# A change to a kernel

A Trainium2 kernel in raw Bass. Each change is traced through the code before it is run; then its result is given, and at the end why.

## The inputs

From the reference program:

~~~python
D_MODEL = 1024
BATCH = 1
SEQ = 256
DEPTH = 2
GRID_W = 64
CTX_LEN = 256
N_MIXERS = 2
N_ATTN_LAYERS = (DEPTH + N_MIXERS - 1) // N_MIXERS
N_RET_LAYERS = DEPTH // N_MIXERS
HEAD_DIM = 64
N_HEADS = D_MODEL // HEAD_DIM
N_KV_HEADS = N_HEADS // 4
GQA_GROUP = N_HEADS // N_KV_HEADS
WINDOW = 128
ATTN_BLOCK = 128
ATTN_PROJ = (N_HEADS + 2 * N_KV_HEADS) * HEAD_DIM
RET_HEADS = D_MODEL // 256
RET_QK_DIM = D_MODEL // RET_HEADS
RET_V_DIM = 2 * D_MODEL // RET_HEADS
RET_VWIDTH = 2 * D_MODEL
RET_CHUNK = 128
RET_PROJ = 2 * D_MODEL + 2 * RET_VWIDTH
D_FF = -(-8 * D_MODEL // (3 * 256)) * 256
ROPE_BASE = 10000.0
EPS = 1e-6
NEG_INF = -1e30
CHUNK = 64
WIN_CHUNKS = WINDOW // CHUNK
BAND = (WIN_CHUNKS + 1) * CHUNK
ATTN_WIDTH = D_MODEL // 2
N_Q_HEADS = ATTN_WIDTH // HEAD_DIM
N_KV_HEADS_2 = N_Q_HEADS // 4
KV_WIDTH = N_KV_HEADS_2 * HEAD_DIM
LRU_WIDTH = D_MODEL
LRU_BLOCKS = 16
LRU_BLOCK = LRU_WIDTH // LRU_BLOCKS
CONV_WIDTH = 4
LRU_C = 8.0
N_MEM = 256
def setup_inputs(seed=0):
    out = dict(first_inputs(seed))
    for name, value in second_inputs(seed + 1).items():
        if name != "x":
            out[name + "_2"] = value
    return out
def setup_inputs(seed=0):
    import zlib
    import numpy as np
    out = dict(_drawn_inputs(seed))
    spreads = {}
    factors = {'norm1_g': 6.348,
     'norm2_g': 5.336,
     'attn_q_norm': 8.0,
     'attn_k_norm': 8.0,
     'attn_sink': 8.0,
     'ret_gn_g': 8.0,
     'gate_bias_2': 3.754,
     'attn_sinks_2': 200.0,
     'lru_ba_2': 64.0,
     'lru_bx_2': 200.0,
     'mem_norm_2': 8.0,
     'ffn1_norm_2': 8.0,
     'w_attn_out_2': 12.498,
     'conv_w_2': 7.709,
     'conv_b_2': 64.0,
     'lru_wa_2': 8.0,
     'lru_wx_2': 24.435,
     'lru_lambda_2': 8.0,
     'ffn2_norm_2': 8.0,
     'w_lru_out_2': 2.852}
    for name, (base, spread) in spreads.items():
        noise = np.random.default_rng([zlib.crc32(name.encode()), seed]).standard_normal(out[name].shape)
        drawn = base * np.exp(spread * noise) if base else spread * noise
        out[name] = jnp.asarray(drawn.astype(out[name].dtype))
    for name, factor in factors.items():
        out[name] = (out[name] * factor).astype(out[name].dtype)
    return out
~~~

## The kernel

This version passes the check below. Parts that the changes do not touch are left out, as marked.

~~~python
from contextlib import ExitStack
import numpy as np
import concourse.bass as bass
from concourse import mybir
F32 = mybir.dt.float32
F32R = mybir.dt.float32r
ALU = mybir.AluOpType
ACT = mybir.ActivationFunctionType
P = 128
D = 1024
DC = D // P
S = 256
FF = 2816
FC = FF // P
COLS = 256
# ... lines 16 to 65 left out
class Job:
# ... lines 67 to 80 left out
    def done(self, l=None):
        return self.taken(l, self.iters - 1, self.per - 1)
# ... lines 83 to 93 left out
SECOND = ["gua", "dna", "memk", "memv", "xr", "yr", "q", "kvlru", "gates", "cq", "lru_out", "attn_out",
          "mem_out", "w_out", "gub", "dnb"]
def plan():
    two = lambda n: columns(DC, n)
    jobs = {
# ... lines 99 to 102 left out
        "gates": two(3 * D), "kvlru": Job([4, 4, 2, 2], [1, 1, 2, 2, 3, 3], 1), "q": two(512), "cq": two(512),
# ... lines 104 to 155 left out
def build(nc, a, out, const_at):
    J = JOBS
    st = ExitStack()
    with st:
        def sb(name, shape, dt=F32, on=st):
            return on.enter_context(nc.sbuf_tensor(name, shape, dt))
        def sem(name):
            return st.enter_context(nc.semaphore(name))
# ... lines 164 to 221 left out
        (gates, gy, XR, XC, R, GI, k_d, v_2, km, vm, probs2, probs_t2, bias2) = arena(
            ("gates", [P, 24, S], F32), ("gy", [P, DC, S], F32), ("XR", [P, DC, S + 4], F32), ("XC", [P, DC, S], F32),
            ("R", [P, DC, S], F32), ("GI", [P, DC, S], F32), ("k_d", [P, 2, S], F32),
            ("v_2", [P, 2, P], F32), ("km", [P, MH, S], F32), ("vm", [P, 2, 512], F32), ("probs2", [P, 4, S], F32),
            ("probs_t2", [P, 2, 2, S], F32), ("bias2", [P, 2, 2 * S], F32))
# ... lines 227 to 239 left out
        acc = st.enter_context(nc.psum_tensor("acc", [P, 2, 2, 512], F32))
        wk = st.enter_context(nc.psum_tensor("wk", [P, 4, 512], F32))
        sc_ps = [wk[:, 0], wk[:, 1]]
        pt_ps = [wk[:, 2], acc[:, 0, 1]]
        o_ps = [wk[:, 3], acc[:, 1, 1]]
        ro_ps = [[wk[:, 2], wk[:, 3]], [acc[:, 1, 0], acc[:, 1, 1]]]
        ry_ps = [[acc[:, 0, 0], acc[:, 0, 1]]] * (RH - 1) + [[wk[:, 0], wk[:, 1]]]
# ... lines 247 to 249 left out
        units_used = sem("units_used")
        acc_free = sem("acc_free")
# ... lines 252 to 272 left out
        swp_ok, rot_ok, rope_ok = sem("swp_ok"), sem("rot_ok"), sem("rope_ok")
        dx_in, dx_e, dc_e, d_ok, rs_ok, rp_ok, ro_ok = [sem(k) for k in ("dx_in", "dx_e", "dc_e", "d_ok", "rs_ok", "rp_ok", "ro_ok")]
        dx_a, bn_ok, mv_ok, gs_ok, gr_ok, y_ok, yt_ok, z_ok, zh_ok, z_done = [sem(k) for k in (
            "dx_a", "bn_ok", "mv_ok", "gs_ok", "gr_ok", "y_ok", "yt_ok", "z_ok", "zh_ok", "z_done")]
        sums_ok = sem("sums_ok")
        cur_ok, conv_ok, xch_ok, xc_ok, zero_ok = [sem(k) for k in ("cur_ok", "conv_ok", "xch_ok", "xc_ok", "zero_ok")]
        e2_ok, cl_ok, mu_ok, gx_ok, b_ok, scan_ok, lru_ok, lruh_ok, lru_done = [sem(k) for k in (
            "e2_ok", "cl_ok", "mu_ok", "gx_ok", "b_ok", "scan_ok", "lru_ok", "lruh_ok", "lru_done")]
        vt_ok, v2_ok, bias_ok = sem("vt_ok"), sem("v2_ok"), sem("bias_ok")
        sum2_ok, mg_ok, mgh_ok, mg_done = [sem(k) for k in ("sum2_ok", "mg_ok", "mgh_ok", "mg_done")]
        soft_ok, pad_ok, z_part = [sem(k) for k in ("soft_ok", "pad_ok", "z_part")]
        fin_t, stored = sem("fin_t"), sem("stored")
        fin_ok = [sem("fin_ok_0"), sem("fin_ok_1")]
        def const(name):
            o, n = const_at[name]
            return a["shape_constants"][:, o:o + n]
        def chunks(w, k0, nk):
            return w[k0 * P:(k0 + nk) * P, :].rearrange("(k p) n -> p k n", p=P)
        def groups_first():
            gs = []
            for h in range(HEADS):
                for ctx in range(2):
                    half = slice(64 * (h % 2), 64 * (h % 2) + 64)
                    keys = slice(S, 2 * S) if ctx else slice(0, 2 * S)
                    tiles = range(2, 4) if ctx else range(4)
                    gs.append(dict(
                        q=[qk[half, h // 2, ctx * S + r * P:ctx * S + (r + 1) * P] for r in range(2)],
                        k=k_dup[half, h // GROUP, keys], nk=keys.stop - keys.start,
                        mask=[window[:, r, keys] for r in range(2)], sink=sinks[:, h:h + 1], scale=HD ** -0.5,
                        v=[v_tok[:, t, 64 * (h // GROUP):64 * (h // GROUP) + 64] for t in tiles],
                        out=o_ps[h // 2 % 2][half, ctx * S:(ctx + 1) * S], pair=h // 2, last=(h % 2 and ctx),
                        probs=probs, probs_t=probs_t, acc=o_ps[h // 2 % 2][:, 0:2 * S],
                        hi=h_hi[:, h // 2, :], lo=h_lo[:, h // 2, :]))
            return gs
        def groups_window():
            gs = []
            for h in range(WH):
                half = slice(64 * (h % 2), 64 * (h % 2) + 64)
                gs.append(dict(
                    q=[q_2[half, h // 2, r * P:(r + 1) * P] for r in range(2)], k=k_d[half, h // 4, :], nk=S,
                    mask=[bias2[:, h % 2, r * S:(r + 1) * S] for r in range(2)], bias=True, sink=sink_l[:, h:h + 1],
                    scale=HD ** -0.5, v=[v_2[:, t, 64 * (h // 4):64 * (h // 4) + 64] for t in range(2)],
                    out=o_ps[h // 2 % 2][half, 0:S], pair=h // 2, last=h % 2, probs=probs2, probs_t=probs_t2,
                    acc=o_ps[h // 2 % 2][:, 0:S], hi=h_hi[:, h // 2, 0:S], lo=h_lo[:, h // 2, 0:S]))
            return gs
        def groups_memory():
            gs = []
            for h in range(MH):
                gs.append(dict(
                    q=[cq_2[:, h, r * P:(r + 1) * P] for r in range(2)], k=km[:, h, :], nk=S, mask=[nomask[:, :]] * 2,
                    sink=None, scale=P ** -0.5, v=[vm[:, t, P * h:P * h + P] for t in range(2)],
                    out=o_ps[h % 2][:, 0:S], pair=PAIRS_WIN + h, last=True, probs=probs2, probs_t=probs_t2, acc=o_ps[h % 2][:, 0:S],
                    hi=h_hi[:, 4 + h, 0:S], lo=h_lo[:, 4 + h, 0:S]))
            return gs
        def normed_in(n, half):
            return nf if not half else nf_c if isinstance(n, int) else nf_m
        def norm_sums(n, half):
            return wk[:, 2 if half else 3, 0:S]
        def attn_base(which, l):
            if which == "first":
                return 0, 0
            return ITEMS0 + l * (ITEMS_WIN + ITEMS_MEM), PAIRS0 + l * (PAIRS_WIN + PAIRS_MEM)
        T_LAG, N_LAG, O_LAG, H_LAG, L_LAG = 3, 2, 5, 7, 8
        def attn_steps(groups):
# ... lines 337 to 342 stand in the diff
        HEAD_ORDER = [8, 9] + list(range(8))
        fin_ps = [[wk[:, 0], wk[:, 1]], [wk[:, 2], acc[:, 0, 0]]]
        block = st.enter_context(nc.Block())
        @block.sync
        def _(sp):
            def stream(name, src, l=None):
                job = J[name]
                def one(it):
                    for p in range(job.body):
                        sp.wait_ge(lo_done, job.unit(l, it, p) + 1)
                        s = src(l, it, p)
                        slot = raw[:, p % SLOTS]
                        dst = slot[:, 0:s.shape[1], :] if s.shape[2] == COLS else \
                            slot[:, 0:2, :].rearrange("p k n -> p (k n)").rearrange("p (c j) -> p c j", j=64)
                        sp.dma_start(dst, s).then_inc(load[p % SLOTS], 16)
                if job.iters == 1:
                    one(0)
                else:
                    with sp.Fori(0, job.iters) as it:
                        one(it)
            def plain(w, k_chunks, col0=0, n=None):
                per = -(-k_chunks // KCH)
                n = n or w.shape[-1]
                def src(l, it, p):
                    m = w if l is None else w[l]
                    b, u = divmod(p, per)
                    blocks = 2
                    while per * blocks % SLOTS:
                        blocks += 2
                    k0 = u * KCH
                    view = chunks(m, k0, min(KCH, k_chunks - k0))[:, :, col0:col0 + n]
                    wide = view[:, :, bass.ts(it, blocks * COLS)]
                    return wide[:, :, b * COLS:(b + 1) * COLS]
                return src
            def gate_up(gate, up):
                def src(l, it, p):
                    b, u = divmod(p, 2)
                    m = (gate, up)[b] if l is None else (gate, up)[b][l]
                    return chunks(m, u * KCH, KCH)[:, :, bass.ts(it, COLS)]
                return src
            sp.dma_start(ident[:, :], const("ident")).then_inc(in_prm0, 16)
            sp.dma_start(prm_rows[0:96, 0, :], a["ada_b"].rearrange("l (r f) -> (l r) f", f=P)).then_inc(in_prm0, 16)
            sp.dma_start(prm_rows[96:104, 0, :], a["c"].rearrange("l (r f) -> (l r) f", f=P)).then_inc(in_prm0, 16)
            sp.dma_start(prm_rows[104:112, 0, :], a["c_ctx"].rearrange("(r f) -> r f", f=P)).then_inc(in_prm0, 16)
            sp.dma_start(prm_rows[112:128, 0, :], a["norm1_g"].rearrange("l (r f) -> (l r) f", f=P)).then_inc(in_prm0, 16)
            stream("ada0a", plain(a["ada_w"][0], DC, 0, 2 * D))
            wqkv = a["attn_w_qkv"][0]
            stream("q0", plain(wqkv, DC, 0, D))
            stream("kv0", plain(wqkv, DC, D, 512))
            stream("ada0b", plain(a["ada_w"][0], DC, 2 * D, 4 * D))
            stream("ada1", plain(a["ada_w"][1], DC))
            stream("wo0", plain(a["attn_w_o"][0], DC))
            stream("gu0", gate_up(a["ffn_w_in"][0][:, 0:FF], a["ffn_w_in"][0][:, FF:2 * FF]))
            stream("dn0", plain(a["ffn_w_out"][0], FC))
            wr = a["ret_w_qkvg"][0]
            stream("rq", plain(wr, DC, 0, D))
            stream("rk", plain(wr, DC, D, D))
            stream("rv", plain(wr, DC, 2 * D, 2 * D))
            stream("rg", plain(wr, DC, 4 * D, 2 * D))
            stream("rwo", plain(a["ret_w_o"][0], 16))
            stream("gu1", gate_up(a["ffn_w_in"][1][:, 0:FF], a["ffn_w_in"][1][:, FF:2 * FF]))
            stream("dn1", plain(a["ffn_w_out"][1], FC))
            with sp.Fori(0, LAYERS2) as l:
                stream("gua", gate_up(a["ffn1_w_gate_2"], a["ffn1_w_up_2"]), l)
# ... lines 407 to 416 left out
                def kvlru(l, it, p):
# ... lines 418 to 420 left out
                stream("kvlru", kvlru, l)
# ... lines 422 to 434 left out
        def _(pool):
            def tokens(dst, src, s):
                for r in range(2):
                    pool.dma_start(dst[:, r * D:(r + 1) * D], src[0, r * P:(r + 1) * P, :]).then_inc(s, 16)
# ... lines 439 to 469 left out
            pool.wait_ge(acc_free, J["dn0"].done())
# ... lines 471 to 474 left out
            with pool.Fori(0, LAYERS2) as l:
                pool.wait_ge(xch_ok, 1 + l)
                pool.tensor_tensor(h_lo[:, :, S:2 * S], XC[:], h_hi[:, :, S:2 * S], ALU.subtract).then_inc(xc_ok, 1)
                pool.wait_ge(acc_free, J["kvlru"].done(l))
# ... lines 479 to 496 left out
        def _(pe):
# ... lines 498 to 585 left out
            def turn_chunk(name, c, dst):
# ... lines 587 to 589 left out
                return pe.matmul(dst, ada_s[0:4, c * P:(c + 1) * P], sel[0:4, :], start=True, stop=True)
# ... lines 591 to 603 left out
            def norm(n, half, l=None):
                pe.wait_ge(sq_ok, n + 1 if l is None else 3 + l)
                src, dst = normed_in(n, half), norm_sums(n, half)
                for c in range(DC):
                    mm = pe.matmul(dst, ones[:, :], src[:, c, :], start=(c == 0), stop=(c == DC - 1))
                mm.then_inc(ss_ok, 1)
            def turn_in(src, s, banks):
                pe.wait_ge(s, 32)
                for g in range(4):
# ... lines 613 to 616 left out
                    dst = banks[g].rearrange("p (c t) -> p c t", c=2)
                    for c in range(2):
                        for r in range(2):
                            f = r * D + (2 * g + c) * P
                            mm = pe.transpose(dst[:, c, r * P:(r + 1) * P], src[:, f:f + P], ident[:, :])
# ... lines 622 to 663 left out
            def turn_parameters(dst, tiles):
                for t in tiles:
                    n = (P, CUR, CUR, PRM3)[t]
                    mm = pe.transpose(dst[:, t * P:t * P + n], prm_rows[0:n, t, :], ident[0:n, 0:n])
                mm.then_inc(prm_t, 1)
            turn_parameters(wk[:, 3], range(1))
# ... lines 670 to 673 left out
            turn_in(rows, in_x, [wk[:, 0], wk[:, 1], wk[:, 2], acc[:, 0, 1]])
            turn_in(rows_c, in_c, [wk[:, 0], wk[:, 1], wk[:, 2], acc[:, 0, 1]])
# ... lines 676 to 680 left out
            for c in range(12):
                turn_chunk("ada0a", c, wk[:, 0, 2 * c:2 * c + 2])
            norm(0, 0)
            norm(1, 1)
            for c in range(12, 16):
                mm = turn_chunk("ada0a", c, wk[:, 0, 2 * c:2 * c + 2])
# ... lines 687 to 689 left out
            turn_parameters(wk[:, 0], range(1, 4))
            both = slice(0, 2 * S)
            product("q0", tok=both, normed=(0, 8))
            def head_sums(cs):
                pe.wait_ge(in_attn, 96)
                for c in cs:
                    pe.wait_ge(hsq, c + 1)
                    pe.matmul(wk[0:20, 0, :], headsum[:, c, :], sq_b[:, c % 2, :], start=(c == 0), stop=(c == 9)).then_inc(hss, 1)
# ... lines 698 to 700 left out
            part_ps = [wk[:, 3], acc[:, 0, 1]]
            for c in range(11):
                if c < 10:
                    if c >= 2:
                        pe.wait_ge(hn, c - 1)
                    pe.matmul(wk[:, 1 + c % 2, :], headback[0:20, HEAD_ORDER[c], :], sd_b[0:20, 0, :], start=True, stop=True).then_inc(hback, 1)
# ... lines 707 to 715 left out
            pe.wait_ge(acc_free, J["kv0"].done())
# ... lines 717 to 724 left out
            def scores(h):
                pe.wait_ge(rope_ok, 8)
                for kt in range(4):
                    if h and kt % 2 == 0:
                        pe.wait_ge(rp_ok, 2 * (h - 1) + kt // 2 + 1)
                    for d in range(2):
                        mm = pe.matmul(wk[:, kt // 2, (kt % 2) * S:(kt % 2) * S + S], r_k[:, 2 * h + d, kt * P:(kt + 1) * P],
                                       r_q[:, 2 * h + d, :], start=(d == 0), stop=(d == 1))
                    if kt % 2:
                        mm.then_inc(rs_ok, 1)
            def values(h):
                pe.wait_ge(acc_free, J["rv"].done())
                pe.wait_ge(rp_ok, 2 * h + 2)
                if h == 1:
                    pe.wait_ge(acc_free, J["rg"].done())
                for r in range(2):
                    if h >= 2:
                        pe.wait_ge(y_ok, 2 * (h - 2) + r + 1)
                    for kt in range(4):
                        mm = pe.matmul(ro_ps[h % 2][r], r_p[:, kt, r * P:(r + 1) * P], r_v[:, kt, RV * h:RV * (h + 1)],
                                       start=(kt == 0), stop=(kt == 3))
                    mm.then_inc(ro_ok, 1)
            def turn_y(h):
                if h:
                    pe.wait_ge(z_ok, h)
                else:
                    pe.wait_ge(acc_free, J["rg"].done())
                for r in range(2):
                    pe.wait_ge(y_ok, 2 * h + r + 1)
                    for c in range(4):
                        o = ry_ps[h][c // 2][:, (c % 2) * S + r * P:(c % 2) * S + (r + 1) * P]
                        mm = pe.transpose(o, r_y[:, r, c * P:(c + 1) * P], ident[:, :])
                mm.then_inc(yt_ok, 1)
            for h in range(RH):
                scores(h)
                values(h)
                if h:
                    turn_y(h - 1)
            turn_y(RH - 1)
            pe.wait_ge(z_ok, RH - 1)
            product("rwo", hi=z_hi, lo=z_lo, needs=lambda u, b: (z_done, u + 1), squared=True)
            turn_in(rows, in_m, [wk[:, 0], wk[:, 1], wk[:, 2], wk[:, 0]])
            product("gu1", normed=8 * 6)
            product("dn1", hi=hid_hi, lo=hid_lo, needs=lambda u, b: (hid_ok, 11 + min(2 * u + 2, 11)), squared=True)
            mem = slice(S, 2 * S)
            with pe.Fori(0, LAYERS2) as l:
                n0 = NORMS1 + l * 4
                product("gua", l, normed=8 * NORMS1 + l * 32)
                norm(n0 + 1, 1, l)
                product("dna", l, hi=hid_hi, lo=hid_lo, needs=lambda u, b: (hid_ok, 22 + min(2 * u + 2, 11) + l * 22), squared=True)
                product("memk", l, tok=mem, needs=lambda u, b: (h_ok, 8 * (NORMS1 + 2) + l * 32))
                product("memv", l, rows_of=range(2, 4))
                product("xr", l, normed=8 * (NORMS1 + 2) + l * 32)
                product("yr", l)
                product("q", l)
                job = J["kvlru"]
                slot_free(job, l, 0, 0)
                slot_free(job, l, 0, 1)
                for p in range(2):
                    unit_ready(job, l, 0, p)
                    for cb in range(2):
                        for k in range(KCH):
                            for i, (ws, xs) in enumerate(((w_hi, h_hi), (w_hi, h_lo), (w_lo, h_hi))):
                                mm = pe.matmul(acc[:, 1 - cb, 0, 0:S], ws[:, p, k, cb * P:(cb + 1) * P], xs[:, p * KCH + k, 0:S],
                                               start=(p == 0 and k == 0 and i == 0), stop=(p == 1 and k == KCH - 1 and i == 2))
                    mm.then_inc(units_used, 1)
                pe.wait_ge(xc_ok, 1 + l)
                for p in range(2, 4):
                    unit_ready(job, l, 0, p)
# ... lines 794 to 802 stand in the diff
                product("gates", l)
                pe.wait_ge(acc_free, J["kvlru"].done(l))
                for r in range(2):
                    mm = pe.transpose(wk[:, 3, r * P:(r + 1) * P], v_T[:, r * P:(r + 1) * P], ident[:, :])
                mm.then_inc(vt_ok, 1)
                product("cq", l)
                pe.wait_ge(acc_free, J["cq"].done(l))
                pe.wait_ge(lru_done, 1 + l)
                pe.wait_ge(v2_ok, 1 + l)
                def recurrence_out(i):
                    k, quarter = divmod(i + 1, 4)
                    job, (it, p) = J["lru_out"], divmod(k, J["lru_out"].body)
                    (b, u), (cb, half) = divmod(p, 2), divmod(quarter, 2)
                    if u == 0 and quarter == 0:
                        slot_free(job, l, it, b)
                    if quarter == 0:
                        unit_ready(job, l, it, p)
                    o, c = acc[:, b % 2, 0, cb * S:(cb + 1) * S], slice(cb * P, (cb + 1) * P)
                    for k in range(half * KCH // 2, (half + 1) * KCH // 2):
                        for n, (ws, xs) in enumerate(((w_hi, h_hi), (w_hi, h_lo), (w_lo, h_hi))):
                            mm = pe.matmul(o, ws[:, p % SLOTS, k, c], xs[:, u * KCH + k, mem],
                                           start=(u == 0 and cb == 0 and k == 0 and n == 0),
                                           stop=(u == 1 and k == KCH - 1 and n == 2), skip_group_check=True)
                    if quarter == 3:
                        mm.then_inc(units_used, 1)
                recurrence_out(-1)
                attention("second", groups_window() + groups_memory(), l, recurrence_out)
                _, pair0 = attn_base("second", l)
                product("attn_out", l, needs=lambda u, b: (o_done, pair0 + PAIRS_WIN + (PAIRS_MEM if b else 0)))
                product("mem_out", l, hi=h_hi[:, 4:8, :], lo=h_lo[:, 4:8, :])
                product("w_out", l, tok=mem, needs=lambda u, b: (mg_done, 2 * u + 2 + l * 4), squared=True)
                product("gub", l, normed=8 * (NORMS1 + 3) + l * 32)
                product("dnb", l, hi=hid_hi, lo=hid_lo, needs=lambda u, b: (hid_ok, 33 + min(2 * u + 2, 11) + l * 22), squared=True)
            for c in range(DC):
                pe.wait_ge(nf_ok, 8 * NORM_LAST + c + 1)
                for r in range(2):
                    mm = pe.transpose(fin_ps[r][c // 4][:, (c % 4) * P:(c % 4 + 1) * P], nf[:, c, r * P:(r + 1) * P], ident[:, :])
                    if c % 4 == 3:
                        mm.then_inc(fin_t, 1)
        @block.scalar
        def _(act):
            def split(job, l, it, p):
                s, nk = p % SLOTS, job.unit_chunks[p]
                act.wait_ge(load[s], job.loaded(l, it, p))
                act.wait_ge(units_used, job.unit(l, it, p) + 1)
                act.copy(w_hi[:, s, 0:nk, :], raw[:, s, 0:nk, :]).then_inc(hi_done, 1)
            def split_diag(job, l, p):
                act.wait_ge(load[p], job.loaded(l, 0, p))
                act.wait_ge(zero_ok, 1 + l)
                src = raw[:, p, 0:2, :].rearrange("p k n -> p (k n)").rearrange("p (c j) -> p c j", j=64)
                dst = w_diag[:, p - 2, 0].rearrange("p (c j) -> p c j", j=P)
                act.copy(dst[0:64, :, 0:64], src[0:64])
                act.copy(dst[64:128, :, 64:128], src[64:128]).then_inc(hi_done, 1)
            def block_done(job, l, it, b):
                act.wait_ge(units_used, job.unit(l, it, job.ends[b]) + SLOTS + 1)
            def ending(job, e):
                return [b for b in range(job.per) if job.ends[b] == e]
            def step(name, evac, l, it, p):
                job = J[name]
                if name == "kvlru" and p >= 2:
                    split_diag(job, l, p)
                else:
                    split(job, l, it, p)
# ... lines 866 to 930 left out
            def pair_deviations(n, shift, layer=0, between=None):
# ... lines 932 to 934 left out
                for half, dst in enumerate((std, std_c)):
                    act.activation(dst[:], norm_sums(n + half, half), ACT.Sqrt, bias=eps[:, 0:1], scale=1.0 / D).then_inc(std_ok, 1)
# ... lines 937 to 1010 left out
                    act.activation(sq_of[:, b % 2], x, ACT.Square).then_inc(sqb_ok, 1)
                return evac
            def q0(l, it, b):
                act.copy(qk[:, bass.ts(it, 4), :][:, 2 * b:2 * b + 2, :], acc[:, b % 2]).then_inc(acc_free, 1)
            def kv0(l, it, b):
                if b == 0:
                    act.copy(qk[:, 8:10, :], acc[:, 0]).then_inc(acc_free, 1)
                else:
                    act.copy(v_tok[:].rearrange("p t n -> p (t n)"), acc[:, 1].rearrange("p a n -> p (a n)"))\
                        .then_inc(acc_free, 1)
            def gate_up(name, T, n0):
                def evac(l, it, b):
                    n = n0 + it + (l * 22 if l is not None else 0)
                    buf = act_buf[:, :, 0:T]
                    if b == 0:
                        if not (isinstance(n, int) and n == 0):
                            act.wait_ge(hid_ok, n)
                        act.activation(buf, acc[:, 0, :, 0:T], ACT.Silu).then_inc(acc_free, 1)
                    else:
                        act.wait_ge(acc_free, J[name].taken(l, it, 1))
                        act.copy(hid_hi[:, bass.ts(it, 2), 0:T], buf).then_inc(hid_hi_ok, 1)
                return evac
            def rope(n0, keys):
                def evac(l, it, b):
                    o = acc[:, b % 2]
                    n = n0 + 2 * it + b
                    if keys:
                        act.copy(r_k[:, bass.ts(it, 4), S:2 * S][:, 2 * b:2 * b + 2, :], o[:, :, S:2 * S])
                    if not (isinstance(n, int) and n == 0):
                        act.wait_ge(rope_ok, n)
                    act.copy(swp[0:64], o[64:128, :, 0:S])
                    act.copy(swp[64:128], o[0:64, :, 0:S]).then_inc(swp_ok, 1)
                return evac
            def rv(l, it, b):
                act.wait_ge(rope_ok, 8)
                act.copy(r_v[:, :, bass.ts(it, 2 * COLS)][:, :, b * COLS:(b + 1) * COLS],
                         acc[:, b % 2].rearrange("p a (r n) -> p (a r) n", r=2)).then_inc(acc_free, 1)
            def rg(l, it, b):
                act.activation(r_g[:, bass.ts(it, 4), :][:, 2 * b:2 * b + 2, :], acc[:, b % 2, :, 0:S], ACT.Silu)\
                    .then_inc(acc_free, 1)
            def memk(l, it, b):
                act.copy(km[:, 2 * b:2 * b + 2, :], acc[:, b, :, 0:S]).then_inc(acc_free, 1)
            def memv(l, it, b):
                act.copy(vm[:, :, b * COLS:(b + 1) * COLS], acc[:, b, :, 0:S]).then_inc(acc_free, 1)
            def xr(l, it, b):
                act.copy(XR[:, bass.ts(it, 4), 4:4 + S][:, 2 * b:2 * b + 2, :], acc[:, b, :, 0:S]).then_inc(acc_free, 1)
            def yr(l, it, b):
                act.activation(gy[:, bass.ts(it, 4), :][:, 2 * b:2 * b + 2, :], acc[:, b, :, 0:S], ACT.Gelu_apprx_tanh)\
                    .then_inc(acc_free, 1)
            def gates_e(l, it, b):
                for cb in range(2):
                    col = cur[:, bass.ts(it, 4)][:, 2 * b + cb:2 * b + cb + 1]
                    ins = act.activation(gates[:, bass.ts(it, 4), :][:, 2 * b + cb, :], acc[:, b, cb, 0:S], ACT.Sigmoid, bias=col)
                ins.then_inc(acc_free, 1)
            def kvlru(l, it, b):
                if b == 0:
                    act.copy(v_T[:], acc[:, 0, 0, 0:S]).then_inc(acc_free, 1)
                elif b == 1:
                    for g in range(2):
                        for half in range(2):
                            ins = act.copy(k_d[64 * half:64 * half + 64, g, :], acc[64 * g:64 * g + 64, 1, 0, 0:S])
                    ins.then_inc(acc_free, 1)
                else:
# ... lines 1074 to 1080 stand in the diff
                act.copy(q_2[:, 2 * b:2 * b + 2, :], acc[:, b, :, 0:S]).then_inc(acc_free, 1)
            def cq_e(l, it, b):
                act.copy(cq_2[:, 2 * b:2 * b + 2, :], acc[:, b, :, 0:S]).then_inc(acc_free, 1)
            def mem_out(l, it, b):
                act.wait_ge(mg_ok, 1 + b + l * 4)
                act.copy(h_hi[:, 2 * b:2 * b + 2, S:2 * S], gates[:, 2 * b:2 * b + 2, :]).then_inc(mgh_ok, 1)
            act.wait_ge(setup, 2)
            act.wait_ge(prm_ok, 1)
            act.activation(c_act[:], prm[:, 0, C_COL:C_COL + 16], ACT.Silu).then_inc(c_ok, 1)
            act.wait_ge(c_ok, 1)
            cc = c_act[:].rearrange("p (w k) -> p k w", w=2)
            act.copy(c_parts[:].rearrange("p k (w s) -> p k w s", s=2)[:, :, :, 0], cc).then_inc(c_hi_ok, 1)
            head("ada0a")
            rest("ada0a", None)
            squares(0, 0, (x_done, 4))
            squares(1, 1, (x_done, X_START))
            head("q0", None, "ada0a", None)
            pair_deviations(0, 0)
            rest("q0", q0)
            act.wait_ge(soft_v, 1)
            act.activation(soft_e[:], soft_t[:], ACT.Exp).then_inc(soft_a, 1)
            head("kv0", None, "q0", q0)
            rest("kv0", kv0)
            act.preload_act_table(ACT.Sqrt)
            for c in range(10):
                if c == 8:
                    tail("kv0", kv0)
                act.wait_ge(acc_free, J["kv0"].taken(None, 0, 0) if c >= 8 else J["q0"].done())
                if c >= 2:
                    act.wait_ge(hss, c - 1)
                act.activation(sq_b[:, c % 2, :], qk[:, c, :], ACT.Square).then_inc(hsq, 1)
            act.wait_ge(hss, 10)
            act.activation(sd_b[0:20, 0, :], wk[0:20, 0, :], ACT.Sqrt, bias=eps[0:20, 0:1], scale=1.0 / HD).then_inc(hstd, 1)
            act.preload_act_table(ACT.Exp)
            for i in range(-SIDE_START - 1, 0):
                beside_first(i)
                c = {-7: 0, -5: 1}.get(i)
                if c is not None:
                    act.wait_ge(hqk, c + 1)
                    for g in range(2):
                        for half in range(2):
                            act.copy(k_dup[64 * half:64 * half + 64, 2 * c + g, :], qk[64 * g:64 * g + 64, 8 + c, :]).then_inc(kd_ok, 1)
            attention("first", groups_first(), None, beside_first, SIDE_TURNS)
            head("wo0")
            rest("wo0", squared_both("wo0", 0), None, None, [lambda: None] * J["wo0"].iters)
            act.preload_act_table(ACT.Sqrt)
            head("gu0", None, "wo0", squared_both("wo0", 0))
            pair_deviations(2, 3)
            rest("gu0", gate_up("gu0", 2 * S, 0), None, ACT.Silu)
            head("dn0", None, "gu0", gate_up("gu0", 2 * S, 0))
            rest("dn0", squared_both("dn0", 3))
            act.preload_act_table(ACT.Sqrt)
            head("rq", None, "dn0", squared_both("dn0", 3))
            pair_deviations(4, 0, 1, lambda: step("rq", None, None, 0, 3))
            rest("rq", rope(0, False), first=4)
            head("rk", None, "rq", rope(0, False))
            rest("rk", rope(4, True))
            head("rv", None, "rk", rope(4, True))
            def decays(h):
                d = r_ds[h % 2]
                act.wait_ge(dx_in, h + 1)
                act.activation(d[:, 0:2, :], d[:, 0:2, :], ACT.Exp).then_inc(dx_e, 1)
                act.activation(d[:, 2:4, :], since, ACT.Exp, scale=decay[:, 0, h:h + 1]).then_inc(dc_e, 1)
                if h:
                    act.wait_ge(d_ok, h)
                act.activation(back_c, since, ACT.Exp, scale=decay[:, 1, 4 + h:5 + h], bias=decay[:, 2, 4 + h:5 + h]).then_inc(dc_e, 1)
            def gn(h):
                for r in range(2):
                    act.wait_ge(mv_ok, 2 * h + r + 1)
                    act.activation(gstd[:, r:r + 1], mv[:, r, 1:2], ACT.Sqrt, bias=eps[:, 0:1]).then_inc(gs_ok, 1)
            def z_high(h):
                act.wait_ge(z_ok, h + 1)
                act.copy(z_hi[:, 4 * h:4 * h + 4, :], act_buf[:].rearrange("p a (b t) -> p (a b) t", b=2)).then_inc(zh_ok, 1)
            act.wait_ge(in_tabs, 48)
            decays(0)
            decays(1)
            rest("rv", rv)
            head("rg", None, "rv", rv)
            rest("rg", rg, None, ACT.Silu)
            head("rwo", None, "rg", rg)
            for h in range(RH + 2):
                if 2 <= h + 2 < RH:
                    decays(h + 2)
                if h >= 2:
                    z_high(h - 2)
                if h < RH:
                    gn(h)
            rest("rwo", squared("rwo"))
            act.preload_act_table(ACT.Sqrt)
            head("gu1", None, "rwo", squared("rwo"))
            deviations(6, 0, 3, layer=1)
            rest("gu1", gate_up("gu1", S, 11), None, ACT.Silu)
            head("dn1", None, "gu1", gate_up("gu1", S, 11))
            rest("dn1", squared("dn1"))
            with act.Fori(0, LAYERS2) as l:
                n0 = NORMS1 + l * 4
                step("gua", None, l, 0, 0)
                act.preload_act_table(ACT.Sqrt)
                deviations(n0, 0, between=lambda c: step("gua", None, l, 0, c // 2) if c in (2, 4) else None)
                rest("gua", gate_up("gua", S, 22), l, ACT.Silu)
                squares(n0 + 1, 1, (x_done, X_MEM))
                head("dna", l, "gua", gate_up("gua", S, 22))
                deviations(n0 + 1, 1, between=lambda c: step("dna", None, l, 0, 2 + c // 2) if c in (2, 4) else None)
                rest("dna", squared("dna"), l, first=5)
                head("memk", l, "dna", squared("dna"))
                rest("memk", memk, l)
                head("memv", l, "memk", memk)
                act.preload_act_table(ACT.Sqrt)
                def memv_xr(c):
                    if c == 1:
                        step("memv", None, l, 0, 3)
                    if c in (3, 5, 7):
                        step("xr", None, l, 0, (c - 3) // 2)
                        evacuate("memv", memv, l, 0, (c - 3) // 2 + 1)
                deviations(n0 + 2, 0, between=memv_xr)
                rest("xr", xr, l)
                head("yr", l, "xr", xr)
                rest("yr", yr, l, ACT.Gelu_apprx_tanh)
                head("q", l, "yr", yr)
                act.preload_act_table(ACT.Sigmoid)
                act.wait_ge(conv_ok, 32 + l * 32)
                act.copy(h_hi[:, :, S:2 * S], XC[:]).then_inc(xch_ok, 1)
                rest("q", q_e, l)
                head("kvlru", l, "q", q_e)
                rest("kvlru", kvlru, l)
                head("gates", l, "kvlru", kvlru)
                def a_squared():
                    for c in range(DC):
                        act.activation(XR[:, c, 0:S], R[:, c, :], ACT.Exp, scale=cur[:, CUR + 8 + c:CUR + 9 + c]).then_inc(e2_ok, 1)
                def a_itself():
                    for c in range(DC):
                        act.activation(R[:, c, :], R[:, c, :], ACT.Exp, scale=cur[:, CUR + c:CUR + c + 1]).then_inc(e2_ok, 1)
                def multiplier():
                    act.wait_ge(cl_ok, 1 + l)
                    act.activation(XR[:, :, 0:S], XR[:, :, 0:S], ACT.Sqrt, scale=-1.0, bias=ones[:, 0:1]).then_inc(mu_ok, 1)
                rest("gates", gates_e, l, ACT.Sigmoid, [a_squared, a_itself, multiplier])
                head("cq", l, "gates", gates_e)
                act.wait_ge(lru_ok, 1 + l)
                act.copy(h_hi[:, :, S:2 * S], XC[:]).then_inc(lruh_ok, 1)
                rest("cq", cq_e, l)
                head("lru_out", l, "cq", cq_e)
                def recurrence_out(i):
                    for k in range(OUT_UNITS + LAG):
                        it, p = divmod(k, J["lru_out"].body)
                        if k >= LAG and split_step(k) == i:
                            if k < OUT_UNITS:
                                step("lru_out", None, l, it, p)
                            else:
                                step("attn_out", None, l, 0, k - OUT_UNITS)
                attention("second", groups_window() + groups_memory(), l, recurrence_out)
                rest("attn_out", None, l)
                head("mem_out", l, "attn_out", None)
                rest("mem_out", None, l)
                for p in range(SLOTS):
                    step("w_out", None, l, 0, p)
                    mem_out(l, 0, p)
                rest("w_out", squared("w_out"), l, first=SLOTS)
                act.preload_act_table(ACT.Sqrt)
                head("gub", l, "w_out", squared("w_out"))
                deviations(n0 + 3, 0)
                rest("gub", gate_up("gub", S, 33), l, ACT.Silu)
                head("dnb", l, "gub", gate_up("gub", S, 33))
                rest("dnb", squared("dnb"), l)
            act.preload_act_table(ACT.Sqrt)
            deviations(NORM_LAST, 0, split_out=False)
            for n, r, half in ((1, 0, 0), (2, 1, 0), (4, 1, 1)):
                act.wait_ge(fin_t, n)
                act.copy(rows[:, r * D + half * 512:r * D + (half + 1) * 512], fin_ps[r][half]).then_inc(fin_ok[r], 1)
        @block.vector
        def _(dve):
            def split(job, l, it, p):
                s, nk = p % SLOTS, job.unit_chunks[p]
                dve.wait_ge(hi_done, job.unit(l, it, p) + 1)
                dve.tensor_tensor(w_lo[:, s, 0:nk, :], raw[:, s, 0:nk, :], w_hi[:, s, 0:nk, :], ALU.subtract).then_inc(lo_done, 1)
            def split_diag(job, l, p):
                src = raw[:, p, 0:2, :].rearrange("p k n -> p (k n)").rearrange("p (c j) -> p c j", j=64)
                hi, lo = [w_diag[:, p - 2, n].rearrange("p (c j) -> p c j", j=P) for n in range(2)]
                dve.wait_ge(hi_done, job.unit(l, 0, p) + 1)
                dve.tensor_tensor(lo[0:64, :, 0:64], src[0:64], hi[0:64, :, 0:64], ALU.subtract)
                dve.tensor_tensor(lo[64:128, :, 64:128], src[64:128], hi[64:128, :, 64:128], ALU.subtract).then_inc(lo_done, 1)
            def block_done(job, l, it, b):
                dve.wait_ge(units_used, job.unit(l, it, job.ends[b]) + SLOTS + 1)
            def ending(job, e):
                return [b for b in range(job.per) if job.ends[b] == e]
            def step(name, l, it, p):
                job = J[name]
                if name == "kvlru" and p >= 2:
                    split_diag(job, l, p)
                else:
                    split(job, l, it, p)
            def evacuate(name, evac, l, it, e):
                for b in ending(J[name], e):
                    if evac:
                        block_done(J[name], l, it, b)
# ... lines 1275 to 1343 left out
            def attention(which, groups, l=None, beside=None):
# ... lines 1345 to 1347 left out
                for i in attn_steps(groups):
# ... lines 1349 to 1362 left out
                    done = 0 <= j < len(items)
                    k = j % 8
                    if done:
# ... lines 1366 to 1373 left out
                    if done:
                        dve.wait_ge(den_ok, first + j + 1)
                        dve.reciprocal(srec[:, k:k + 1], sden[:, k:k + 1]).then_inc(rec_ok, 1)
                    if done:
# ... lines 1378 to 1395 left out
            def square_last(name, l=None):
                n = J[name].iters * J[name].per - 1
                dve.wait_ge(acc_free, J[name].done(l))
# ... lines 1399 to 1401 left out
            def residual(layer, gate, both, bpi):
                def evac(l, it, b):
                    x = xT[:, bass.ts(it, 2 * bpi), :]
                    for cb in range(2):
                        for half in range(2 if both else 1):
                            t = slice(half * S, half * S + S)
                            col = mod[:, layer, bass.ds(gate * 8 + it * 2 * bpi + 2 * b + cb, 1), half]
                            ins = dve.scalar_tensor_tensor(x[:, 2 * b + cb, t], acc[:, b % 2, cb, t], col, x[:, 2 * b + cb, t],
                                                           ALU.mult, ALU.add)
                    ins.then_inc(acc_free, 1)
# ... lines 1412 to 1429 left out
            def rope(n0, dst):
                def evac(l, it, b):
# ... lines 1432 to 1436 left out
                    dve.tensor_tensor(dst[:, bass.ts(it, 4), 0:S][:, 2 * b:2 * b + 2, :], rot[:], swp[:], ALU.add).then_inc(rope_ok, 1)
# ... lines 1438 to 1462 left out
            def inputs():
                banks = [wk[:, 0], wk[:, 1], wk[:, 2], acc[:, 0, 1]]
# ... lines 1465 to 1474 left out
            dve.tensor_copy(prm[:, 0, :], wk[:, 3, 0:P]).then_inc(prm_ok, 1)
# ... lines 1476 to 1487 left out
            def first_modulations():
                dve.wait_ge(ada_sum, 1)
                modulations(1, 0, wk[:, 0, 0:32].rearrange("p (c w) -> p c w", w=2), 0, 16)
            pair_norm(0, gain_at(0, 0), 0, before=first_modulations)
            dve.wait_ge(prm_t, 2)
            dve.tensor_copy(prm[:, 1:3, 0:CUR], wk[:, 0, P:3 * P].rearrange("p (t n) -> p t n", t=2)[:, :, 0:CUR]).then_inc(prm_ok, 1)
            dve.tensor_copy(prm[:, 3, 0:PRM3], wk[:, 0, 3 * P:3 * P + PRM3]).then_inc(prm_ok, 1)
# ... lines 1495 to 1502 left out
            def chained(ins):
                ins.then_inc(soft_ok, 1)
# ... lines 1505 to 1528 left out
            part_ps = [wk[:, 3], acc[:, 0, 1]]
            for c in range(11):
                if c < 10:
# ... lines 1532 to 1534 left out
                    dve.scalar_tensor_tensor(qk[:, n, :], qk[:, n, :], prm[:, 3, col:col + 1], wk[:, 1 + c % 2, :], ALU.mult, ALU.mult)\
# ... lines 1536 to 1585 left out
            for h in range(RH + 2):
                if h < RH:
                    dve.wait_ge(d_ok, h + 1)
                    for b in range(2):
# ... lines 1590 to 1592 left out
                        dve.scalar_tensor_tensor(r_p[:, 2 * b:2 * b + 2, :], wk[:, b, :].rearrange("p (k n) -> p k n", k=2), RQ ** -0.5,
# ... lines 1594 to 1607 left out
                if h >= 2:
                    g = h - 2
                    dve.wait_ge(acc_free, J["rg"].done())
# ... lines 1611 to 1629 left out
            turned_in(8, 1, [wk[:, 0], wk[:, 1], wk[:, 2], wk[:, 0]])
# ... lines 1631 to 1636 left out
            with dve.Fori(0, LAYERS2) as l:
# ... lines 1638 to 1663 left out
                def conv(w):
                    for c in range(DC):
                        src, tap = XR[:, c, 1 + w:1 + w + S], cur[:, CONV_W + 8 * w + c:CONV_W + 8 * w + c + 1]
                        if w == 0:
                            ins = dve.tensor_scalar(XC[:, c, :], src, tap, cur[:, CONV_B + c:CONV_B + c + 1], ALU.mult, ALU.add)
                        else:
                            dve.wait_ge(conv_ok, 8 * (w - 1) + c + 1 + l * 32)
                            ins = dve.scalar_tensor_tensor(XC[:, c, :], src, tap, XC[:, c, :], ALU.mult, ALU.add)
                        ins.then_inc(conv_ok, 1)
                dve.memset(XR[:, :, 0:4], 0.0).then_inc(pad_ok, 1)
                dve.wait_ge(pad_ok, 1 + l)
                dve.wait_ge(acc_free, J["xr"].done(l))
# ... lines 1676 to 1680 left out
                head("kvlru", l, "q", None)
                rest("kvlru", None, l)
                head("gates", l, "kvlru", None)
# ... lines 1684 to 1700 left out
                dve.tensor_copy(v_2[:].rearrange("p r n -> p (r n)"), wk[:, 3, 0:S]).then_inc(v2_ok, 1)
# ... lines 1702 to 1750 left out
~~~

## The check

Each version is built for the chip and then run in the instruction-level simulator with its race detector on. The run must end, and the outputs must be finite and agree with the reference within bounds. A version can fail by a data race, a semaphore race, a deadlock, NaN or inf, wrong values, a read of memory that it has not written, or a refusal by the build. The simulator fills memory that was never written with NaN and refuses most reads of bytes that still belong to an earlier tile.

## Change 1, to the kernel above

~~~diff
--- before.py
+++ after.py
@@ -337,6 +337,8 @@
             return range(2 * len(groups) - 2 + L_LAG + 1)
         def group_at(i, lag, groups):
             return (i - lag) // 2 if (i - lag) % 2 == 0 and 0 <= (i - lag) // 2 < len(groups) else None
+        def lru_ps(b):
+            return acc[:, b % 2] if b < 4 else wk[:, 2 * (b - 4):2 * (b - 4) + 2]
         OUT_UNITS = J["lru_out"].body * J["lru_out"].iters
         def split_step(k):
             return min(max(4 * (k - SLOTS) + 3, 0), 4 * OUT_UNITS - 2)
@@ -794,9 +796,9 @@
                     wh, wl = w_diag[:, p - 2, 0], w_diag[:, p - 2, 1]
                     for c in range(DC):
                         b = 2 * (p - 1) + c // 4
-                        if c % 4 == 0:
+                        if c % 4 == 0 and b < 4:
                             slot_free(job, l, 0, b)
-                        o = acc[:, b % 2, (c % 4) // 2, (c % 2) * S:(c % 2) * S + S]
+                        o = lru_ps(b)[:, (c % 4) // 2, (c % 2) * S:(c % 2) * S + S]
                         for i, (w, x) in enumerate(((wh, h_hi), (wh, h_lo), (wl, h_hi))):
                             mm = pe.matmul(o, w[:, c * P:(c + 1) * P], x[:, c, mem], start=(i == 0), stop=(i == 2))
                     mm.then_inc(units_used, 1)
@@ -1074,7 +1076,7 @@
                     dst, bias = (R, BA) if b < 4 else (GI, BX)
                     for c in range(4):
                         cc = 4 * (b % 2) + c
-                        ins = act.activation(dst[:, cc, :], acc[:, b % 2, c // 2, (c % 2) * S:(c % 2) * S + S], ACT.Sigmoid,
+                        ins = act.activation(dst[:, cc, :], lru_ps(b)[:, c // 2, (c % 2) * S:(c % 2) * S + S], ACT.Sigmoid,
                                              bias=cur[:, bias + cc:bias + cc + 1])
                     ins.then_inc(acc_free, 1)
             def q_e(l, it, b):
~~~

### Trace

1. Hunk 1 adds `lru_ps(b)`: `acc[:, b % 2]` for b < 4, else a two-bank slice of `wk`. Hunk 2 limits PE's `slot_free(job, l, 0, b)` to b < 4 and sends the diagonal matmuls to `lru_ps(b)`. Hunk 3 makes the ScalarE sigmoid read `lru_ps(b)`. Semaphores touched: `acc_free`, through the dropped wait. `units_used` and the increments stay.

2. Indices. `Job([4, 4, 2, 2], [1, 1, 2, 2, 3, 3], 1)` has units 0..3, and blocks 0,1 end at unit 1, 2,3 at unit 2, 4,5 at unit 3. On PE, `b = 2 * (p - 1) + c // 4`: p=2 gives b=2 (c 0..3) and b=3; p=3 gives b=4 and b=5. So b=4 takes `wk[:, 0:2]` and b=5 takes `wk[:, 2:4]`. At c=0,1 the bank is wk 0, columns 0:256 and 256:512; c=2,3 wk 1; c=4,5 wk 2; c=6,7 wk 3. Each output is 256 fp32 inside one 2 KiB bank. ScalarE's `c // 2` and `(c % 2) * S` pick the same places, with `cc = 4 * (b % 2) + c` unchanged. Both tensors yield [P, 2, 512], and the helper is in the enclosing scope of both engines' code.

3. Operands. PE writes fp32 PSUM and ScalarE reads PSUM, both legal by the Trainium skill's PSUM page. Does `start` harm a neighbour? At c=1 the start clears the written bits of wk 0, but c=0 already stopped, and nothing accumulates there again. Its data stays, as that page states.

4. Is `wk` idle when b=4 is first written? Banks 2 and 3 last held norm sums, `wk[:, 2 if half else 3, 0:S]`: half 0 in bank 3, half 1 in bank 2. ScalarE reads them in `deviations`, raising `std_ok`. PE waits `h_ok` at `8 * (NORMS1 + 2) + l * 32` before `memk`, past norm n0+1, and `xr` is `normed=`, past norm n0+2. Those normalized results come after the deviations, so both sums were read before kvlru's PE instructions.

5. Banks 0 and 1 at l=0: the last printed use is `turn_in(rows, in_m, ...)`, emptied by `turned_in(8, 1, ...)` on VectorE. ScalarE's `squares(n0 + 1, 1, (x_done, X_MEM))` follows it, and PE's `norm(n0 + 1, 1, l)` waits `sq_ok`. At l=1: scores, transposes and outputs from the previous attention used all four; PE waited `o_done` for every window and memory pair within `attn_out`, and PE issued that long before. Score reads precede the outputs that depend on them. The `v_2` copy of wk 3 raised `v2_ok`, awaited by PE in the same trip.

6. The dropped wait. Formerly b=4 waited for b=2's evacuation of acc half 0. Now PE runs unit 3 while ScalarE may still read acc banks. Do they share one? Unit 3 writes wk 0..3 only, so no bank collision. Does the wait guard anything else? The weights are at `w_diag[:, p - 2]`, index 0 for p=2 and 1 for p=3, guarded by `unit_ready`; `h_hi`, `h_lo` are only read. Nothing else rested on it.

7. Next users of acc. `product("gates", l)` takes blocks 0 and 1; its slot wait lies in left-out lines, but `acc_free` is a count that still rises six times in kvlru. Waiting two blocks back means b=4, then b=5, which come after b=2 and b=3 on ScalarE, an in-order queue. The wait is thus stricter than the memory needs, and not weaker.

8. Next users of wk. The transposes into `wk[:, 3, ...]` come after `pe.wait_ge(acc_free, J["kvlru"].done(l))`, which is the increment of b=5's last sigmoid, so wk 0..3 have all been read. VectorE reads wk 3 after that. Scores write wk 0 and 1 only after `cq` is done.

9. Progress. ScalarE evacuates b=4 and b=5 once `units_used` passes unit 3, and the increment remains on the last matmul. PE needs fewer waits, so no new cycle arises. ScalarE alone still raises the six `acc_free` counts in order, so waits for them meet the same increments. Pool's `done(l)` wait is unaffected.

10. The riskiest new access is b=5's write into wk 2 and 3, where norm sums and the value transposes live. It is closed before by the `h_ok` waits, and after by the `acc_free` wait for `done(l)`. VectorE's left-out lines could only matter with an unseen wk use. The forecast is a clean run with unchanged values.

Verdict before the run: it passes the check (chance of passing: 92 in 100).

### Result

The version failed with a data race.

~~~text
RaceCondition: Single-core race (core 0)
READ(R) without proper synchronization with prior op WRITE(R) which is Activation instruction #971, but this READ is only synchronized with Activation instructions through #969.
Prior Instruction I-13494 : ACT Activation wait:S[units_used]>=R[Activation_tmp_13491] out=[dt.float32@R_set:[[2048, 128], [1, 256]]] in=[dt.float32@acc_set:[[2048, 128], [1, 256]], dt.float32@cur_set+80:[[136, 128], [1, 1]], 1, 0] func=ActivationFunctionType.Sigmoid 
Current Instruction I-13522 : ACT Activation out=[dt.float32@XR_set:[[2080, 128], [1, 256]]] in=[dt.float32@R_set:[[2048, 128], [1, 256]], 0, dt.float32@cur_set+128:[[136, 128], [1, 1]], 0] func=ActivationFunctionType.Exp  update:S[e2_ok]++1
~~~

## Trying a fix

The prior write, #971, is ScalarE's kvlru sigmoid of b=2, c=0 from acc bank 0 into `R[:, 0]`. The current read is c=0 of `a_squared`, and ScalarE is known complete only through #969. Queue order does not make a write visible to a later read on the same engine. Before hunk 2, PE's `slot_free` for b=4 and b=5 awaited the evacuations of b=2 and b=3, and ScalarE's `units_used` wait for unit 3 brought that back. With `and b < 4` this path is gone, contrary to step 6's "Nothing else rested on it". `R[:, 4:8]`, from b=3, is equally exposed. The repair must order all eight writes before `a_squared`; waiting there for kvlru's `done(l)` does, keeps the earlier PE start, and covers `a_itself` too.

~~~diff
--- before.py
+++ after.py
@@ -1208,4 +1208,5 @@
                 head("gates", l, "kvlru", kvlru)
                 def a_squared():
+                    act.wait_ge(acc_free, J["kvlru"].done(l))
                     for c in range(DC):
                         act.activation(XR[:, c, 0:S], R[:, c, :], ACT.Exp, scale=cur[:, CUR + 8 + c:CUR + 9 + c]).then_inc(e2_ok, 1)
~~~

All six kvlru evacuations precede the wait on ScalarE, so it counts both blocks that fill `R` and cannot deadlock on work behind it. The full count leaves no kvlru increment outside it, unlike a wait for b=3 alone; gates evacuations on ScalarE are ordered anyway. The remaining risk is another reader, likely in left-out VectorE lines, that leaned on the dropped wait. That seems small, because PE's gates slots still count b=4 and b=5. Chance of passing: 88 in 100.

The patched version passed the check.

The pass confirms that the one wait orders the `R` reads behind their writes, with no deadlock; the patched version was not run on a chip. It cures the fault and keeps unit 3's early start. The full count also waits for b=4 and b=5, which write `GI`, not `R`. "PE's gates slots still count b=4 and b=5" is a guess at left-out lines. The body of `slot_free` is left out as well, so that it waited two blocks back is inferred; the message and the passing patch agree with it.

## Why change 1 failed

The deciding rule comes from the message: ScalarE's queue order does not synchronize a read with its own earlier write. Before the change a round trip through PE protected the reads. The Trainium skill's VectorE page reports stale same-engine reads, ScalarE included, for consecutive operations. Here the eight `GI` sigmoids of b=4 and b=5 lie between, so harm on a chip is unlikely but not run.

The trace in hindsight. Step 6 went wrong: "Nothing else rested on it." It tested the removed wait only against what PE's matmuls write (`acc`, now `wk`) and read (`w_diag`, `h_hi`, `h_lo`), and named b=2 while omitting b=3. It never asked what the wait ordered for ScalarE after PE's next `units_used` increment. The printed code showed the need: `a_squared` reads `R` on the engine that wrote it, and nothing in its loop waits.

Step 7's point about the reuse of `acc` by gates concerns a different hazard and did not cover `R`. Step 9's argument that fewer waits add no cycle holds for deadlock only. Step 10 named the `wk` write of b=5 as the riskiest access; the message instead concerns an unchanged read whose ordering was removed. Its claim that VectorE's left-out lines "could only matter with an unseen wk use" was false for the same reason as step 6: a reader of `R` there could also have rested on the dropped wait. Its forecast of a clean run was wrong.

To carry over. When a buffer-slot wait is dropped because the new buffer does not need it, follow the semaphore chain through the other engine and back: a later read on the engine that raised the count may have had that round trip as its only proof that its own write was complete.
